# A change to a kernel

A Trainium2 kernel in Tile. Each change is traced through the code before it is run; then its result is given, and at the end why.

## The inputs

From the reference program:

~~~python
D_MODEL = 2048
BATCH = 1
SEQ = 256
DEPTH = 2
CHUNK = 64
Q_BLOCK = 128
N_MIXERS = 2
CONV_WIDTH = 31
N_HEADS = 16
QK_NOPE_DIM = 128
QK_ROPE_DIM = 64
V_HEAD_DIM = 128
Q_LORA_RANK = 512
KV_LORA_RANK = 512
D_FF = 4 * D_MODEL
ROPE_THETA = 10000.0
NORM_EPS = 1e-6
LN_EPS = 1e-5
N_CONV_LAYERS = (DEPTH + 1) // 2
N_MLA_LAYERS = DEPTH // 2
kernel_name = "hybrid_conformer_conv_mla_sqrelu_trunk"
_drawn_inputs = setup_inputs
def setup_inputs(seed: int = 0) -> dict:
    key = jax.random.key(seed)
    ks = iter(jax.random.split(key, 32))
    f32 = jnp.float32
    def dense(shape, fan_in):
        return jax.random.normal(next(ks), shape, f32) * (fan_in ** -0.5)
    def gain(shape):
        return 1.0 + 0.02 * jax.random.normal(next(ks), shape, f32)
    def bias(shape):
        return 0.02 * jax.random.normal(next(ks), shape, f32)
    Nc, Nm, D = N_CONV_LAYERS, N_MLA_LAYERS, D_MODEL
    x = jax.random.normal(next(ks), (BATCH, SEQ, D), f32)
    positions = jnp.broadcast_to(jnp.arange(SEQ, dtype=jnp.int32)[None, :], (BATCH, SEQ))
    return {
        "x": x,
        "positions": positions,
        "norm_mixer_g": gain((DEPTH, D)),
        "norm_mlp_g": gain((DEPTH, D)),
        "conv_w_pw1": dense((Nc, D, 2 * D), D),
        "conv_b_pw1": bias((Nc, 2 * D)),
        "conv_w_dw": dense((Nc, CONV_WIDTH, D), CONV_WIDTH),
        "conv_b_dw": bias((Nc, D)),
        "conv_ln_g": gain((Nc, D)),
        "conv_ln_b": bias((Nc, D)),
        "conv_w_pw2": dense((Nc, D, D), D),
        "conv_b_pw2": bias((Nc, D)),
        "mla_w_in": dense((Nm, D, Q_LORA_RANK + KV_LORA_RANK + QK_ROPE_DIM), D),
        "mla_q_norm_g": gain((Nm, Q_LORA_RANK)),
        "mla_kv_norm_g": gain((Nm, KV_LORA_RANK)),
        "mla_w_q_up": dense((Nm, Q_LORA_RANK, N_HEADS * (QK_NOPE_DIM + QK_ROPE_DIM)), Q_LORA_RANK),
        "mla_w_kv_up": dense((Nm, KV_LORA_RANK, N_HEADS * (QK_NOPE_DIM + V_HEAD_DIM)), KV_LORA_RANK),
        "mla_w_o": dense((Nm, N_HEADS * V_HEAD_DIM, D), N_HEADS * V_HEAD_DIM),
        "mlp_w1": dense((DEPTH, D, D_FF), D),
        "mlp_w2": dense((DEPTH, D_FF, D), D_FF),
        "final_norm_g": gain((D,)),
    }
def setup_inputs(seed=0):
    import zlib
    import numpy as np
    out = dict(_drawn_inputs(seed))
    spreads = {}
    factors = {'norm_mixer_g': 4.019,
     'conv_b_pw1': 4.105,
     'conv_ln_g': 3.94,
     'conv_ln_b': 4.626,
     'conv_b_pw2': 2.671,
     'mla_q_norm_g': 8.0,
     'mla_kv_norm_g': 8.0,
     'final_norm_g': 2.905}
    for name, (base, spread) in spreads.items():
        noise = np.random.default_rng([zlib.crc32(name.encode()), seed]).standard_normal(out[name].shape)
        drawn = base * np.exp(spread * noise) if base else spread * noise
        out[name] = __import__('jax').numpy.asarray(drawn.astype(out[name].dtype))
    for name, factor in factors.items():
        out[name] = (out[name] * factor).astype(out[name].dtype)
    return out
~~~

## The kernel

This version passes the check below. Parts that the changes do not touch are left out, as marked.

~~~python
import math
from contextlib import ExitStack
from fractions import Fraction
import concourse.bass as bass
import concourse.tile as tile
from concourse import mybir
from concourse._compat import with_exitstack
from concourse.masks import make_identity
F32 = mybir.dt.float32
F32R = mybir.dt.float32r
BF16 = mybir.dt.bfloat16
I32 = mybir.dt.int32
AF = mybir.ActivationFunctionType
ALU = mybir.AluOpType
AX = mybir.AxisListType
P = 128
D = 2048
KC = D // P
T = 2
S = T * P
FF = 4 * D
NB = 512
NNB = D // NB
W = 31
PAD = W - 1
H = 16
DN = 128
DR = 64
DV = 128
QR = 512
KR = 512
CHUNK = 64
PARTS = 4
PAD_CONST = 24
PAD_VECS = 16
PAD_SMALL = 8
PAD_RIGHT = 40
PAD_XT = 16
PAD_ASIDE = 16
PAD_KV = 48
PAD_STATS = 48
PAD_O = 16
WB = 6
LOOK = WB // 2 - 1
LAST_PE = 18
BUT_ONE_PE = 8
SIDE = 2
LAST_SIDE = (3, 6, 6)
JOIN = 14
LEAD = 7
# ... lines 51 to 59 stand in the diff
TOKENS_AT = 3
EPS = 1e-6
LN_EPS = 1e-5
SCALE = (DN + DR) ** -0.5
NEG = -1.0e30
TWO_PI = 2.0 * math.pi
def two_pi_parts(n, bits=6):
    rest = Fraction("6.283185307179586476925286766559005768394338798750")
    parts, lsb = [], Fraction(1, 8)
    for _ in range(n):
        q = (rest // lsb) * lsb
        parts.append(float(q))
        rest -= q
        lsb /= 1 << bits
    return parts
PI_PARTS = two_pi_parts(9)
@with_exitstack
def trunk_kernel(
    ctx: ExitStack,
    tc: tile.TileContext,
    x: bass.AP,
    positions: bass.AP,
    norm_mixer_g: bass.AP,
    norm_mlp_g: bass.AP,
    conv_w_pw1: bass.AP,
    conv_b_pw1: bass.AP,
    conv_w_dw: bass.AP,
    conv_b_dw: bass.AP,
    conv_ln_g: bass.AP,
    conv_ln_b: bass.AP,
    conv_w_pw2: bass.AP,
    conv_b_pw2: bass.AP,
    mla_w_in: bass.AP,
    mla_q_norm_g: bass.AP,
    mla_kv_norm_g: bass.AP,
    mla_w_q_up: bass.AP,
    mla_w_kv_up: bass.AP,
    mla_w_o: bass.AP,
    mlp_w1: bass.AP,
    mlp_w2: bass.AP,
    final_norm_g: bass.AP,
    inv_freq: bass.AP,
    out: bass.AP,
):
    nc = tc.nc
    PSUM = bass.MemoryType.PSUM
    const = ctx.enter_context(tc.tile_pool(name="const", bufs=1))
    main = ctx.enter_context(tc.tile_pool(name="main", bufs=1))
    wpool = ctx.enter_context(tc.tile_pool(name="wpool", bufs=2))
    small = ctx.enter_context(tc.tile_pool(name="small", bufs=1))
    psum, psum_cx = {}, [ExitStack()]
    def repool(name, **banks):
        psum_cx[0].close()
        psum_cx[0] = ExitStack()
        psum.clear()
        for kind, n in banks.items():
            psum[kind] = psum_cx[0].enter_context(tc.tile_pool(name=kind + name, bufs=n, space=PSUM, reuse_waits="tile"))
    ctx.callback(lambda: psum_cx[0].close())
    const.tile([P, PAD_CONST], F32, name="pad_const")
    small.tile([P, PAD_SMALL], F32, tag="pad_small", name="pad_small", bufs=1)
    edge = ctx.enter_context(tc.tile_pool(name="edge", bufs=1, side="right"))
    pad_right = edge.tile([P, PAD_RIGHT], F32, name="pad_right")
    nc.gpsimd.memset(pad_right, 0.0)
    uid = [0]
    def nm(s):
        uid[0] += 1
        return f"{s}_{uid[0]}"
    def acc_tile():
        return psum["acc"].tile([P, NB], F32, tag="acc", name=nm("acc"))
    def tr_tile():
        return psum["tr"].tile([P, NB], F32, tag="tr", name=nm("tr")) if "tr" in psum else acc_tile()
    def load(srcs, nj, pool=None):
        shape = [P, nj, sum(src.shape[-1] for src in srcs)]
        if pool is None:
            raw = wpool.tile(shape, F32, tag="raw", name=nm("raw"), bufs=3)
        else:
            raw = pool.tile(shape, F32, tag="more", name=nm("raw"), bufs=1)
        at = 0
        for src in srcs:
            nc.sync.dma_start(raw[:, :, at : at + src.shape[-1]], src)
# ... lines 140 to 229 left out
        at = 0
# ... lines 231 to 238 left out
        at = 0
# ... lines 240 to 261 left out
    xh = lambda k: xt[k // 4][:, k % 4, :S]
# ... lines 263 to 265 left out
    xh_kt = lambda k, t: xh(k)[:, t * P : (t + 1) * P]
    xl_kt = lambda k, t: xl(k)[:, t * P : (t + 1) * P]
    def residual_stage(last, gain, r_scale=None):
        ssq = small.tile([P, T, NNB], F32, tag="ssq", name=nm("ssq"), bufs=2) if last else None
# ... lines 270 to 278 left out
        def prepare(n, only=None):
            sl = slice(n * NB, (n + 1) * NB)
            if last:
                if gain is not None:
                    for j in range(2):
                        to_T(xs, 4 * n + 2 * j, xh, xl, gain)
# ... lines 285 to 306 left out
                if u == 0 and n_end:
                    before()
            if n_end:
                for t in range(T):
                    for u in range(nk // 4 - n_end, nk // 4):
                        products(u, t)
                    add(n, ps, t)
                    prepare(n, t)
                    finish(t)
            else:
                for t in range(T):
                    add(n, ps, t)
                due.append(n)
        while due:
            prepare(due.pop(0))
    NPAIR = FF // P // PARTS // 2
    A11, A22, A12, S3, S1, S2, S4 = range(7)
    class Unit:
        def __init__(self, src, nj, chunks):
            self.src, self.nj, self.chunks = src, nj, chunks
    class Chunk:
        def __init__(self, prep, run, after=(), now=None, ahead=None):
            self.prep, self.run, self.after, self.now, self.ahead = prep, run, after, now, ahead
    def hi_lo(n):
        hi = wpool.tile([P, n, NB], F32R, tag="hi", name=nm("hi"), bufs=WB)
        lo = wpool.tile([P, n, NB], F32R, tag="lo", name=nm("lo"), bufs=WB)
        return [hi, lo]
    def split_into(parts, src):
        nc.scalar.activation(parts[0], src, AF.Copy)
        nc.vector.tensor_tensor(parts[1], src, parts[0].bitcast(F32), op=ALU.subtract)
    def stream(chunks, todo, blocked, pool):
        units = list(dict.fromkeys(unit for unit, _ in chunks))
        raws, parts, homes = {}, {}, {}
        def start(home):
            if len(raws) < len(units):
                unit = units[len(raws)]
                homes[unit] = home
                raws[unit] = load([unit.src], unit.nj, home)
        done = [0]
        def next_step():
            if todo and (todo[0] not in blocked or blocked[todo[0]]()):
                todo.pop(0)()
        def prep():
            n = done[0]
            if n == len(chunks):
                return
            done[0] += 1
            unit, c = chunks[n]
            unit.chunks[c].prep(raws[unit], parts.setdefault(unit, {}))
            if done[0] < len(chunks):
                unit, c = chunks[done[0]]
                if unit.chunks[c].ahead is not None:
                    unit.chunks[c].ahead(raws[unit])
                unit, c = chunks[n]
            if c == unit.last_read:
                start(homes[unit])
        for home in (None, None, None, pool):
            start(home)
        for n, (unit, c) in enumerate(chunks):
            chunk = unit.chunks[c]
            while done[0] < min(n + WB, len(chunks)):
                for _ in range(2 if len(todo) > 4 else 1):
                    next_step()
                prep()
            if done[0] == len(chunks):
                for fn in todo[: 2 if n < len(chunks) - 1 else None]:
                    todo.remove(fn)
                    fn()
            chunk.run(parts[unit])
            if chunk.now is not None:
                chunk.now()
            todo += chunk.after
        while todo:
            todo.pop(0)()
    def mlp(layer, ssq, next_gain, finish=None, before=None, last_w1=None):
        w1, w2 = mlp_w1[layer], mlp_w2[layer]
        r2 = small.tile([P, T], F32, tag="r2", name=nm("r2"), bufs=2)
        made_stage, pre, first_tiles, blocked, n_s, sums_left = [], [], {}, {}, [0], []
        def u_tile():
            return first_tiles.pop("u", None) or mp.tile([P, 2, S], F32, tag="U", name=nm("U"), bufs=N_U)
# ... lines 387 to 393 stand in the diff
                ps = []
                def chunk(h):
                    def prep(raw, parts):
                        parts[h] = [a.rearrange("p a (j n) -> p (a j) n", n=P) for a in hi_lo(2)]
                        split_into(parts[h], raw[:, 8 * h : 8 * h + 8, :])
                    def run(parts):
                        if not ps:
# ... lines 401 to 407 stand in the diff
                                if low:
                                    nc.tensor.matmul(o, wl[:, j, :], xh(k), start=False, stop=False)
                                else:
                                    nc.tensor.matmul(o, wh[:, j, :], xh_k(k), start=k == 0, stop=False)
                                    nc.tensor.matmul(o, wh[:, j, :], xl(k), start=False, stop=k == KC - 1)
                    def out():
                        if b == 0:
                            held["u"] = u_tile()
                        nc.scalar.activation(held["u"][:, b, :], ps[0], AF.Relu)
                    if h == 0:
                        return Chunk(prep, run)
                    return Chunk(prep, run, [square, forms, part] + extra if b == 1 else [], now=out)
                unit = Unit(rows(w1, 0, KC, ((q * NPAIR + p) * 2 + b) * P, P), KC, [chunk(h) for h in range(2)])
                unit.last_read = 1
                return unit
            def square():
                n_s[0] += 1
                v = held["u"]
                if p in sevens:
                    held["f"] = f = f_tile()
                    nc.scalar.activation(f[:, 0:4, :].rearrange("p (b t) n -> p b (t n)", b=2), v, AF.Square)
                    held["src"], shape = f[:, 1:8, :], [P, 7, P]
                else:
                    nc.scalar.activation(v, v, AF.Square)
                    held["src"], shape = v, [P, 2, S]
                held["hl"] = [mp.tile(shape, F32R, tag="s" + c, name=nm("s" + c), bufs=N_S) for c in "hl"]
            def forms():
                if p in sevens:
                    f = held["f"]
                    nc.vector.tensor_tensor(
                        f[:, 4:6, :], f[:, 0:1, :].broadcast_to([P, 2, P]), f[:, 1:3, :], op=ALU.subtract
                    )
                    nc.vector.tensor_tensor(f[:, 6, :], f[:, 1, :], f[:, 5, :], op=ALU.subtract)
                    nc.vector.tensor_tensor(f[:, 7, :], f[:, 3, :], f[:, 6, :], op=ALU.subtract)
            def part():
                hs[p] = held["hl"]
                split_into(hs[p], held["src"])
            blocked[square] = lambda: n_s[0] < N_S and not (p in sevens and sums_left)
            return [up_unit(b) for b in range(2)]
        def down_units(hs, q, n2, held, final):
            sevens = SEVENS[layer][q]
            last_seven = max(sevens)
            last_plain = max((p for p in range(NPAIR) if p not in sevens), default=None)
            last = q == PARTS - 1
            if last and not made_stage:
                made_stage.append(residual_stage(True, next_gain, r2))
            nssq, _, prepare = made_stage[0] if last else (None, None, None)
            na, nb = 2 * n2, 2 * n2 + 1
            ends = (1, nb), (1, na), (0, nb), (0, na)
            banks, seen = held
            outs = {(1, nb): "P2", (1, na): "Q3", (0, nb): "P4", (0, na): "Q0"}
            tail = last and n2 == NNB // 2 - 1 and finish is not None
            kept, kept_uv = [], []
            def xs_add(n, src, t):
                sl = slice(n * NB, (n + 1) * NB)
                nc.vector.scalar_tensor_tensor(
                    out=xs[:, t, sl], in0=src, scalar=r2[:, t : t + 1], in1=xs[:, t, sl], op0=ALU.mult, op1=ALU.add
                )
            def mm(name, sh, sl, mh, ml, stop):
                if name not in banks:
                    banks[name] = acc_tile()
                mm3(banks[name], sh, sl, mh, ml, name not in seen, stop)
                seen.add(name)
            def plain(p, k, part, n, t):
                gh, gl = (a[:, k, t * P : (t + 1) * P] for a in hs[p])
                bs = n - na
                mm(outs[t, n], gh, gl, part[0][:, bs, :], part[1][:, bs, :], (last or (t, n) == (0, na)) and p == last_plain and k == 1)
            def early():
                u, v = (kept_uv[0][:, i, :] for i in range(2))
                def first():
                    nc.vector.tensor_tensor(u, u, banks["Q6"], op=ALU.subtract)
                    nc.vector.tensor_tensor(v, u, banks["Q7"], op=ALU.subtract)
                def second():
                    xs_add(nb, banks["P1"], 1)
                    xs_add(nb, v, 0)
                def third():
                    nc.vector.tensor_tensor(u, banks["Q5"], u, op=ALU.subtract)
                    nc.vector.tensor_tensor(v, banks["Q5"], v, op=ALU.subtract)
                def fourth():
                    sums_left.clear()
                    xs_add(na, u, 1)
                    xs_add(na, v, 0)
                return [first, second, third, fourth]
            def end():
                if not last:
                    xs_add(na, banks.pop("Q0"), 0)
                    seen.remove("Q0")
                    return
                for t, n in ((0, nb), (1, nb), (1, na), (0, na)):
                    xs_add(n, banks[outs[t, n]], t)
                pre.extend((prepare, n) for n in (na, nb))
            def finale():
                before(nssq)
                for t in range(T):
                    for n in (nb, na):
                        for p, parts in kept:
                            for k in range(2):
                                plain(p, k, parts[k], n, t)
                        xs_add(n, banks[outs[t, n]], t)
                        prepare(n, t)
                    finish(nssq, t)
            def next_prepare():
                if pre:
                    fn, n = pre.pop(0)
                    fn(n)
            def plain_unit(p):
                def chunk(k):
                    def prep(raw, parts):
                        parts[k] = hi_lo(2)
                        split_into(parts[k], raw[:, k, :].rearrange("p (b n) -> p b n", b=2))
                    def run(parts):
                        if tail and p >= NPAIR - 3:
                            if k == 0:
                                kept.append((p, parts))
                            if p == last_plain and k == 1:
                                finale()
                            return
                        for t, n in ends:
                            plain(p, k, parts[k], n, t)
                    after = []
                    if p == NPAIR - 2 and last and n2 == NNB // 2 - 1:
                        after = [next_prepare]
                    if k == 1 and p == last_plain and not tail:
                        return Chunk(prep, run, now=end)
                    return Chunk(prep, run, after)
                return [chunk(k) for k in range(2)], 1
            def seven_unit(p):
                x, tt = [], []
                gh_gl = lambda f: (a[:, f, :] for a in hs[p])
                closing = final and p == last_seven
                def run(names):
                    def fn(parts):
                        for name, f, key, i in names:
                            part = parts[key]
                            mm(name, *gh_gl(f), part[0][:, i, :], part[1][:, i, :],
                               closing and (not last or name in ("P1", "Q5", "Q6", "Q7")))
                    return fn
                def close_one():
                    sums_left.append(n2)
                    kept_uv.append(mp.tile([P, 2, NB], F32, tag="W", name=nm("W"), bufs=1))
                    nc.scalar.activation(kept_uv[0][:, 0, :], banks["P1"], AF.Copy)
                def close_two():
                    for t, n in ((1, nb), (1, na)):
                        xs_add(n, banks[outs[t, n]], t)
                def close_four():
                    while todo and last:
                        todo.pop(0)()
                    first, *others = early()
                    if not last:
                        xs_add(nb, banks["P4"], 0)
                    todo[:0] = [first, *others]
                def leave():
                    n_s[0] -= 1
                def sums(raw):
                    x.append(raw.rearrange("p j (b n) -> p (j b) n", b=2))
                    tt.extend(mp.tile([P, 2, NB], F32, tag=c, name=nm(c), bufs=1) for c in ("T", "V"))
                    nc.vector.tensor_tensor(
                        tt[0], x[0][:, 0:1, :].broadcast_to([P, 2, NB]), x[0][:, 1:3, :], op=ALU.add
                    )
                def one(raw, parts):
                    parts["one"] = hi_lo(1)
                    split_into(parts["one"], x[0][:, 1:2, :])
                    nc.vector.tensor_tensor(tt[1][:, 0, :], tt[0][:, 0, :], x[0][:, 2, :], op=ALU.add)
                def two(raw, parts):
                    parts["two"] = hi_lo(2)
                    split_into(parts["two"], x[0][:, 2:4, :])
                    nc.vector.tensor_tensor(tt[1][:, 1, :], tt[1][:, 0, :], x[0][:, 3, :], op=ALU.add)
                def t13(raw, parts):
                    parts["t13"] = hi_lo(2)
                    split_into(parts["t13"], tt[0])
                def t24(raw, parts):
                    parts["t24"] = hi_lo(2)
                    split_into(parts["t24"], tt[1])
                return [
                    Chunk(one, run([("P1", A11, "one", 0)]), now=close_one if closing else None, ahead=sums),
                    Chunk(
                        two, run([("Q3", S4, "two", 0), ("P2", A12, "two", 1)]),
                        now=close_two if closing and not last else None,
                    ),
                    Chunk(t13, run([("Q5", S1, "t13", 0), ("Q7", S3, "t13", 1)])),
                    Chunk(
                        t24, run([("Q6", S2, "t24", 0), ("P4", A22, "t24", 1)]),
                        now=(close_four if closing else leave if not last and n2 == q % 2 else None),
                    ),
                ], 1
            made = []
            for p in range(NPAIR):
                chunks, last_read = seven_unit(p) if p in sevens else plain_unit(p)
                unit = Unit(rows(w2, 2 * (q * NPAIR + p), 2, na * NB, 2 * NB), 2, chunks)
                unit.last_read = last_read
                made.append(unit)
            return made
        with ExitStack() as cx:
            mp = cx.enter_context(tc.tile_pool(name=f"mp{layer}", bufs=1, reuse_waits="tile"))
            todo, chunks = [], []
            mp.tile([P, PAD_ASIDE], F32, name="pad_aside")
            aside = mp.tile([P, S], F32R, name="aside")
            mp.tile([P, 64 - PAD_ASIDE], F32, name="pad_aside2")
            spare.append(lambda: mp.tile([P, 2, NB], F32, tag="W", name=nm("W"), bufs=1)[:, 0, :])
            def norm():
                r = rms_rstd(ssq, NNB, D, "n")
                nc.vector.tensor_tensor(r2, r, r, op=ALU.mult)
            def put(unit, cs=None):
                chunks.extend((unit, c) for c in (range(len(unit.chunks)) if cs is None else cs))
            def ups(hs, q):
                end = norm if q == 0 else last_w1 if q == PARTS - 1 else None
                return [
                    unit for p in MADE[layer][q]
                    for unit in up_units(
                        hs, q, p,
                        [end] if p == MADE[layer][q][-1] and end is not None
                        else [second_copy] if (q, p) == (0, MADE[layer][0][1]) else [],
                    )
                ]
            def second_copy():
                nc.scalar.activation(aside, xh(0).bitcast(F32), AF.Copy)
            hs, run = {}, ({}, set())
            for unit in ups(hs, 0):
                put(unit)
            for q in range(PARTS):
                now, hs = hs, {}
                more = ups(hs, q + 1) if q < PARTS - 1 else []
                for n2 in ((0, 1) if q % 2 else (1, 0)):
                    final = q == PARTS - 1 or n2 == 1 - q % 2
                    units = down_units(now, q, n2, run, final)
                    sevens = [p for p in SEVENS[layer][q]]
                    plain = [p for p in range(NPAIR) if p not in sevens]
                    if more:
                        for c in ORDERS[not final]:
                            put(more.pop(0) if c == "T" else units[(sevens if c == "S" else plain).pop(0)])
                        if not final:
                            assert not more and not sevens and not plain
                    else:
                        for unit in units:
                            put(unit)
                    if final:
                        run = ({}, set())
# ... lines 645 to 648 left out
    with ExitStack() as cx:
# ... lines 650 to 692 left out
        def conv_mm(c, k0, nk=4):
            for k in range(k0, k0 + nk):
                wh, wl = conv_w(UC * c + k // 8, k % 8)
                for b in range(2):
                    bs = slice(b * P, (b + 1) * P)
                    o = pss[c][b][:, :S]
                    nc.tensor.matmul(o, wh[:, bs], xh(k), start=k == 0, stop=False)
                    nc.tensor.matmul(o, wh[:, bs], xl(k), start=False, stop=False)
                    nc.tensor.matmul(o, wl[:, bs], xh(k), start=False, stop=k == KC - 1)
# ... lines 702 to 800 left out
        def dve_taps(c, fill):
            n, last = 0, turns.get("last")
            lead = 0 if c in (0, KC - 1) else LEAD
            while sum(len(v) for v in left.values()) > rest(c):
# ... lines 805 to 809 left out
                k = next((k for k in ready[:2] if k != last), None)
# ... lines 811 to 824 left out
                last = turns["last"] = k
# ... lines 826 to 859 left out
        with tc.manual_schedule():
# ... lines 861 to 885 left out
            def turn0(n):
                for j in range(2):
                    pt = acc_tile() if n == 2 else sum_tile() if n == 1 or j == 1 else None
                    to_T(xn, 4 * n + 2 * j, xh, xl, g_mix[0], pt)
# ... lines 890 to 1078 left out
        at = cx.enter_context(tc.tile_pool(name="at", bufs=1, reuse_waits="tile"))
# ... lines 1080 to 1131 left out
                raw = raws[n] = wpool.tile(shape, F32, tag="raw", name=nm("raw"), bufs=3)
# ... lines 1133 to 1156 left out
        at.tile([P, PAD_KV], F32, name="pad_kv")
# ... lines 1158 to 1536 left out
~~~

## The check

Each version is built for the chip and then run in the instruction-level simulator with its race detector on. The run must end, and the outputs must be finite and agree with the reference within bounds. A version can fail by a data race, a semaphore race, a deadlock, NaN or inf, wrong values, a read of memory that it has not written, or a refusal by the build. The simulator fills memory that was never written with NaN and refuses most reads of bytes that still belong to an earlier tile. Tile gives a tile its slot at its first write; tiles of one tag take their slots in the order in which the code first writes them, while other ready work may be reordered; a deadlock over slots is found when the kernel is built. The race detector takes semaphore waits and drains, with what follows from them, as order. Queue order serves between TensorE's matmuls and transposes, except in the row-tile case below; on another engine it does not order a compute instruction's write after an earlier compute instruction's read, whatever the distance. It also counts as data races, when nothing orders them, two engines on one PSUM bank and 32-partition quadrant, reads included; two matmuls from different row tiles of one tiling mode into one bank and quadrant; and two Pool instructions in which different Q7 cores both read or both write the same 16 partitions, the cores being counted from each operand's start partition. A wait on an engine's compute instruction covers its earlier compute instructions. Most reads of SBUF or PSUM bytes last written under another tensor's name are refused, padding included.

## Change 1, to the kernel above

~~~diff
--- before.py
+++ after.py
@@ -51,9 +51,9 @@
 REST = (16, 18, 22)
 LAST_REST = (20, 16, 0)
 FILL_AT = (5, 15)
-ORDERS = "TS" * 8, "TS" * 8
+ORDERS = "TSTO" + "TS" * 6, "TSTO" + "TS" * 6
 N_S, N_U = 10, 4
-SEVENS = tuple((tuple(range(8)),) * 3 + (last,) for last in ((0, 2, 4), (0, 2)))
+SEVENS = tuple(((0, 1, 3, 4, 5, 6, 7),) * 3 + (last,) for last in ((0, 2, 4), (0, 2)))
 MADE = tuple((range(8),) * 3 + (last,) for last in ((0, 2, 1, 3, 4, 5, 6, 7),) * 2)
 N_WARM = 14
 N_WARM_LN = (4, 20, 6)
@@ -387,7 +387,7 @@
         def f_tile():
             return first_tiles.pop("f", None) or mp.tile([P, 8, P], F32, tag="W", name=nm("W"), bufs=1)
         def up_units(hs, q, p, extra):
-            follows = q > 0
+            follows = [q > 0 and (q, p) != (1, MADE[layer][1][0]), q > 0]
             sevens = SEVENS[layer][q]
             held = {}
             def up_unit(b):
@@ -401,7 +401,7 @@
                             ps.append(acc_tile()[:, :S])
                         wh, wl = parts.pop(h)
                         o = ps[0]
-                        xh_k = lambda k: aside if k == 0 and follows else xh(k)
+                        xh_k = lambda k: aside if k == 0 and follows[b] else xh(k)
                         for low in (h, 1 - h):
                             for j in range(8):
                                 k = 8 * h + j
~~~

### Trace

1. Hunks in order.
 - `ORDERS`: each string becomes `TSTO` plus six `TS`, which is 8 T, 7 S, 1 O.
 - `SEVENS`: quarters q=0..2 lose p=2, which becomes a plain pair. This touches the PSUM names P2, Q3, P4, Q0, the tags "sh"/"sl", W, U, and the counter `n_s`.
 - `follows`: a two-element list; unit b=0 of (1, 0) takes `xh(0)` instead of `aside`.
 - `xh_k`: indexes `follows[b]`.

2. Do the orders use every unit? `more` holds 16 up units per quarter, 8 per pass. The lists hold 7 sevens and the one plain pair, so `assert not more and not sevens and not plain` holds after the second pass.

3. Is `xh(0)` a legal and current operand? Both are [P, S] moving operands. The same unit already reads `xh(0)` against `wl` and `xl(0)` against `wh`, so the block is live at that point. `aside` copies it in `second_copy`, tied to (0, 1), ahead of its readers. Same values either way.

4. Does a plain pair add into the right outputs? `outs` maps (1,nb) to P2, (1,na) to Q3, (0,nb) to P4, (0,na) to Q0. On a non-last close, P2 and Q3 go straight to t=1 in `close_two`, and P4 to (0,nb) in `close_four`. None of these three feeds `early`, which uses P1, Q5, Q6, Q7. O is the fourth letter and p=7 closes at the end, so the product lands first. An S precedes O, so P2, Q3 and P4 are already started. Q0 is started by its own first product, stopped at k=1, added to `xs` by `end`, popped and removed from `seen`; the next pass starts it afresh.

5. Is there a bank for Q0? The sevens hold P1, P2, Q3, Q5, Q6, Q7, P4: seven of eight banks. The eighth alternates between up tiles. O follows a finished T unit whose Relu reads `ps[0]`, then Q0 takes that bank, and `now=end` reads it before the next T. Slot waits order PE against ScalarE and VectorE.

6. Does `square` handle p=2? It squares in place in U, `src` is [P, 2, S], and `forms` does nothing. 512 elements fit the 896-element slots of the "s" tags, and `plain` reads only k=0,1.

7. `n_s` rises once per square, but only a seven unit has `leave`. Does the missing decrement stall anything? After q=0's downs, 8+8-7=9; after q=1's, 9+8-7=10. In q=2, pass one, `n_s[0] < N_S` is false, so four U tiles of q=3 (pairs 0, 2, 1, 3) stay unsquared. Pass two starts with T for pair 4: the fifth U is written in code before the first square, with `N_U` at 4.

8. Is that a cycle? The fifth Relu waits for U of pair 0 and holds one bank. S0 uses the other seven banks, freed by `early`, which sits at the front of `todo` and runs during that T. S0 leaves, `n_s`=9, and the square of pair 0 is issued during the next T's preparation. That square needs U and the W slot, released after `fourth`; it needs neither the fifth U nor its bank. Other ready work may pass a waiting first write, so the Relu resumes. The sixth U waits similarly for pair 2: its f needs part 0, and two "s" slots are free (8 of 10 held). No cycle, provided the scheduler may move the later square ahead. Whether a manual schedule encloses `mlp` is left out.

9. Correction on the count: q=2 gives 7 leaves for 8 squares, so q=3's pair 7 stays blocked. Is `hs[7]` missing when read? In q=3 both passes are final; at p=4 (layer 0) or p=2 (layer 1) `while todo and last: todo.pop(0)()` ignores the block and emits square, forms, part and, where one is passed, `last_w1`. Plain pair 7 comes later in that pass. Pair 7 is not in q=3's sevens, so it wants no W tile. Pair 6 is squared after S7's leave, ahead of its use. `last_w1` merely comes later; its body is left out.

10. Real "s" slots: the count errs high, so no part is issued beyond ten live pairs. Races: all new accesses are in Tile's tracked tiles.

11. Weighing: the riskiest access is the fifth U write in q=2, closed by the square's independence from it, with `todo.pop(0)()` closing the blocked pair 7. If the ScalarE order were fixed as written, a slot deadlock would come first. The forecast is a pass, with deadlock as the alternative.

Verdict before the run: it passes the check (chance of passing: 64 in 100).

### Result

The version deadlocked.

~~~text
DeadlockException: Deadlock detected!
Tile U_1382_9364 (needed by I-9365, InstActivation from kernel.py::416) is waiting for a slot of tag 'U' of pool 'mp0' (bufs=4); all of that tag's slots are held by U_1246_8521, U_1276_8724, U_1311_8933, U_1346_9142.
Tile raw_1385_9370 (needed by I-9371, InstDMACopy from kernel.py::139) is waiting for a slot of tag 'raw' of pool 'wpool' (bufs=3); all of that tag's slots are held by raw_1351_9151, raw_1368_9255, raw_1374_9280.
Tile acc_1408_9430 (needed by I-9431, InstMatmult from kernel.py::411) is waiting for a slot of tag 'acc' of pool 'accm' (bufs=8); all of that tag's slots are held by acc_1379_9307, acc_1386_9372, acc_1389_9380, acc_1390_9384, acc_1394_9394, acc_1395_9398, acc_1398_9406, acc_1399_9410.
If the tiles on a line above must be live at the same time, raise bufs= for their tag or give some of them another tag.
  line 1533, in kernel: with tile.TileContext(nc) as tc:
~~~

## Trying a fix

Step 7 found it: `leave` never counts the plain pair out, so `n_s` reaches 10 and four unsquared tiles, U_1246 to U_1346, hold `bufs=4` when U_1382 needs its slot. Step 8's escape fails. A repair must decrement in `end`, in the quarter's second pass.

~~~diff
--- before.py
+++ after.py
@@ -493,4 +493,6 @@
                     xs_add(na, banks.pop("Q0"), 0)
                     seen.remove("Q0")
+                    if n2 == q % 2:
+                        n_s[0] -= 1
                     return
                 for t, n in ((0, nb), (1, nb), (1, na), (0, na)):
~~~

Eight squares now meet eight departures in each of the first three quarters, so every quarter begins at 8 and at most two U tiles wait when pair 4 is written. The decrement follows the last products that read `hs[2]`, so an s slot really comes free. The risk is a second fault that the deadlock hid, such as the bank for Q0 or the r2 that `end` reads in quarter 0; both appear ordered by the printed code. Chance of passing: 84 in 100.

The patched version passed the check.

The run confirms that counting the plain pair out removes the deadlock; it was not run on a chip. The patch cures the fault for the check, adds no order to the data path, and gives up no part of the change. The cause says a repair "must decrement in `end`", but `end` is one place: the plain unit's last chunk could carry the decrement too. The run did not test the hunks singly, so `follows` is not proven alone.

## Why change 1 failed

The rule is that when a tile's release is written behind the write that needs its slot, the build may deadlock unless the release is shown to be able to run first. It comes from the slot rules: a first write waits for a free slot, and a pair's U is freed only after its square. Before the change all eight pairs of quarters 0 to 2 were sevens, so each got its `leave` in the second pass, and the next quarter could square two pairs in its first pass.

On a chip. The build stops while the instructions are being ordered, so no program exists and nothing reaches a chip.

The trace in hindsight. Step 8 went wrong. Step 7 had the leak, the four unsquared tiles and the fifth U; step 8 even had the full banks. It then dismissed them with "Other ready work may pass a waiting first write, so the Relu resumes", and ended "provided the scheduler may move the later square ahead". That ordering was assumed, not shown. Whether a manual schedule encloses `mlp` stands in lines left out, so the printed code does not show what kept the square behind the Relu. Step 8 is also wrong in that `early` frees all seven of the earlier banks: it reads only P1, Q5, Q6 and Q7, while P2 and Q3 are read in `close_two` and P4 in `close_four`.

The printed code shows the intent: `blocked[square]` holds a square, and with it its U, until `n_s` counts an "s" slot free. Losing that pacing was the fault to forecast.

Step 11's "the square's independence from it" repeats the assumption. Step 9's account of pair 7 concerns a path that was not run. The patched version has no such leftover, since its counts balance.

To carry over. When a change moves work from one kind of unit to another, count every hand-kept counter's increments and decrements per quarter for both kinds, and carry the balance through all quarters. If a tile's release is written after the write that needs its slot, do not close the cycle on a hoped-for reordering.
